# A change to a kernel

A Trainium2 kernel in raw Bass. Each change is traced through the code before it is run; then its result is given, and at the end why.

## The inputs

From the reference program:

~~~python
D_MODEL = 1024
BATCH = 1
SEQ = 512
DEPTH = 2
N_A_LAYERS = DEPTH // 2
N_B_LAYERS = DEPTH - N_A_LAYERS
CONV_WIDTH = 3
N_HEADS = 16
HEAD_DIM = D_MODEL // N_HEADS
N_KV_HEADS = 4
GQA_GROUP = N_HEADS // N_KV_HEADS
CMP_BLOCK = 32
CMP_STRIDE = 16
CMP_HIDDEN = 4 * HEAD_DIM
SEL_BLOCK = 64
SEL_TOP = 16
WINDOW = 512
Q_BLOCK = 128
N_EXPERTS = 16
N_GROUPS = 4
EXPERTS_PER_GROUP = N_EXPERTS // N_GROUPS
TOP_K = 2
D_FF_EXPERT = D_MODEL // 2
ALPHA = (2 * DEPTH) ** 0.25
BETA = (8 * DEPTH) ** -0.25
LN_EPS = 1e-5
NEG = -1e30
FORCE = 1e9
kernel_name = "hybrid_shortconv_nsa_yoco_moe"
_drawn_inputs = setup_inputs
def setup_inputs(seed: int = 0) -> dict:
    key = jax.random.key(seed)
    ks = jax.random.split(key, 24)
    f32 = jnp.float32
    D = D_MODEL
    nrm = lambda k, shape, s: jax.random.normal(k, shape, f32) * s
    gate_pattern = jnp.repeat(jnp.array([0.0, 0.0, 1.0, 0.0, 0.0, 1.0], f32), D)
    return {
        "x": nrm(ks[0], (BATCH, SEQ, D), 1.0),
        "c": nrm(ks[1], (BATCH, D), 1.0),
        "ada_w": nrm(ks[2], (DEPTH, D, 6 * D), 0.1 * D ** -0.5),
        "ada_b": gate_pattern[None, :] + nrm(ks[3], (DEPTH, 6 * D), 0.02),
        "ln_g": 1.0 + nrm(ks[4], (DEPTH, 2, D), 0.02),
        "ln_b": nrm(ks[5], (DEPTH, 2, D), 0.02),
        "conv_w_in": nrm(ks[6], (N_A_LAYERS, D, 3 * D), D ** -0.5),
        "conv_w": nrm(ks[7], (N_A_LAYERS, CONV_WIDTH, D), CONV_WIDTH ** -0.5),
        "conv_b": nrm(ks[8], (N_A_LAYERS, D), 0.02),
        "conv_w_out": nrm(ks[9], (N_A_LAYERS, D, D), BETA * D ** -0.5),
        "w_kv": nrm(ks[10], (D, 6 * N_KV_HEADS * HEAD_DIM), D ** -0.5),
        "cmp_pe": nrm(ks[11], (2, CMP_BLOCK, HEAD_DIM), 0.02),
        "cmp_w1": nrm(ks[12], (2, CMP_BLOCK * HEAD_DIM, CMP_HIDDEN), (CMP_BLOCK * HEAD_DIM) ** -0.5),
        "cmp_b1": nrm(ks[13], (2, CMP_HIDDEN), 0.02),
        "cmp_w2": nrm(ks[14], (2, CMP_HIDDEN, HEAD_DIM), CMP_HIDDEN ** -0.5),
        "cmp_b2": nrm(ks[15], (2, HEAD_DIM), 0.02),
        "w_qg": nrm(ks[16], (N_B_LAYERS, D, N_HEADS * HEAD_DIM + 3 * N_HEADS), D ** -0.5),
        "b_g": nrm(ks[17], (N_B_LAYERS, 3 * N_HEADS), 0.02),
        "w_o": nrm(ks[18], (N_B_LAYERS, N_HEADS * HEAD_DIM, D), BETA * (N_HEADS * HEAD_DIM) ** -0.5),
        "router_w": nrm(ks[19], (D, N_EXPERTS), D ** -0.5),
        "router_bias": nrm(ks[20], (N_EXPERTS,), 0.01),
        "w_gu": nrm(ks[21], (DEPTH, N_EXPERTS, D, 2 * D_FF_EXPERT), D ** -0.5),
        "w_down": nrm(ks[22], (DEPTH, N_EXPERTS, D_FF_EXPERT, D), BETA * D_FF_EXPERT ** -0.5),
    }
def setup_inputs(seed=0):
    import zlib
    import numpy as np
    out = dict(_drawn_inputs(seed))
    spreads = {}
    factors = {'cmp_pe': 13.681, 'cmp_b1': 5.288, 'cmp_b2': 4.704, 'b_g': 26.675}
    for name, (base, spread) in spreads.items():
        noise = np.random.default_rng([zlib.crc32(name.encode()), seed]).standard_normal(out[name].shape)
        drawn = base * np.exp(spread * noise) if base else spread * noise
        out[name] = __import__('jax').numpy.asarray(drawn.astype(out[name].dtype))
    for name, factor in factors.items():
        out[name] = (out[name] * factor).astype(out[name].dtype)
    return out
~~~

## The kernel

This version passes the check below. Parts that the changes do not touch are left out, as marked.

~~~python
from contextlib import ExitStack
import concourse.bass as bass
from concourse import mybir
F32 = mybir.dt.float32
F32R = mybir.dt.float32r
BF16 = mybir.dt.bfloat16
U32 = mybir.dt.uint32
ALU = mybir.AluOpType
ACT = mybir.ActivationFunctionType
AX_X = mybir.AxisListType.X
P = 128
BANK = 512
D = 1024
SEQ = 512
DEPTH = 2
KD = D // P
TT = SEQ // P
NH, HD, NKV = 16, 64, 4
GQA = NH // NKV
NCMP, CMP_STRIDE, CMP_BLOCK = 31, 16, 32
NE, NG, EPG, FF = 16, 4, 4, 512
# ... lines 22 to 25 left out
NRAW = 6
NSPLIT = 3
NADA = 4
CAP = 128
# ... lines 30 to 43 stand in the diff
            for i in range(2) for kh in range(2)]
    qw = [w_qg[0].rearrange("(k p) n -> p k n", p=P)[:, :, g * 2 * P:(g + 1) * 2 * P] for g in range(NKV)]
    ow = [cols4(w_o[0], kh, n * BANK) for n in range(2) for kh in range(2)]
    B_CONV = 0
    B_COUT = B_CONV + len(conv_in)
# ... lines 49 to 58 left out
    with ExitStack() as ctx:
# ... lines 60 to 64 left out
        def at(name, shape, dt, offset):
            return nc.alloc_sbuf_tensor_at(name, shape, dt, offset=offset)
# ... lines 67 to 73 left out
        class Count:
            pool = {}
            def __init__(self, name, total=0):
                if name not in Count.pool:
                    Count.pool[name] = [sem(name), 0]
                self.sem, self.base = Count.pool[name]
                Count.pool[name][1] += total
            def at(self, value):
                return self.sem, self.base + value
# ... lines 83 to 87 left out
        KB = 1024
        X0 = region(16416)
        U0 = region(32 * KB)
        V0 = region(32 * KB)
        S0 = region(40 * KB + 128)
        A0 = region(12 * KB)
        rows = at("rows", [P, 3, D], F32, A0)
        ident = new("ident", [P, P], F32)
        identb = new("identb", [P, P], BF16)
        ones_col = new("ones_col", [P, 1], F32)
# ... lines 98 to 100 left out
        small = new("small", [P, P], F32)
        silu_c = new("silu_c", [P, KD], F32)
# ... lines 103 to 110 left out
        acol = new("acol", [P, KD], F32)
        bcol = new("bcol", [P, KD], F32)
        rbias = new("rbias", [P, NE], F32)
        xt = at("xt", [P, TT, D], F32, X0)
        z = at("z", [P, 4, SEQ + 2], F32, X0)
        ct = at("ct", [P, 4, SEQ], F32, X0 + 4 * (SEQ + 2) * 4)
        u_hi = at("u_hi", [P, KD, SEQ], F32R, U0)
        u_lo = at("u_lo", [P, KD, SEQ], F32R, U0 + 16 * KB)
        u_t = at("u_t", [P, KD, SEQ], F32, U0 + 16 * KB)
        v_hi = at("v_hi", [P, KD, SEQ], F32R, V0)
        v_lo = at("v_lo", [P, KD, SEQ], F32R, V0 + 16 * KB)
        ada = at("ada", [P, NADA, D], F32, S0)
        acc = at("acc", [P, 2, D], F32, S0 + 16 * KB)
        bias0 = at("bias0", [P, D], F32, S0 + 24 * KB)
        modrow = at("modrow", [P, D], F32, S0 + 28 * KB)
# ... lines 126 to 135 stand in the diff
        hi_done, lo_done, blk_used = sem("hi_done"), sem("lo_done"), sem("blk_used")
        x_in = sem("x_in")
        small_clear, small_in, small_t, small_ready = (sem("small_clear"), sem("small_in"),
                                                       sem("small_t"), sem("small_ready"))
        silu_ready = sem("silu_ready")
        const_step, const_v = sem("const_step"), sem("const_v")
# ... lines 142 to 146 left out
        stored = sem("stored")
# ... lines 148 to 156 stand in the diff
        def row_slot(key):
            return ROW_SLOT[key[0], key[2]]
        def row_count(key):
            return sum(row_slot(k) == row_slot(key) for k in row_plan[:R[key]])
        def row(key):
            return rows[:, row_slot(key), :]
        def wait_row(eng, key):
            eng.wait_ge(row_in[row_slot(key)], 16 * (row_count(key) + 1))
        def row_free(eng, *keys):
            for key in keys:
                eng.sem_inc(row_used[row_slot(key)], 1)
        def load_block(sp, b, src):
            if b >= NRAW:
                sp.wait_ge(blk_used, b - NRAW + 1)
            sp.dma_start(shape_block(raw[:, b % NRAW, :], src), src).then_inc(raw_in[b % NRAW], 16)
        def split_hi(act, b):
            act.wait_ge(raw_in[b % NRAW], 16 * (b // NRAW + 1))
            if b >= NSPLIT:
                act.wait_ge(blk_used, b - NSPLIT + 1)
            nc.scalar.activation(w_hi[:, b % NSPLIT, :], raw[:, b % NRAW, :], ACT.Copy).then_inc(hi_done, 1)
        def split_lo(dve, b):
            dve.wait_ge(hi_done, b + 1)
            s = b % NRAW
            nc.vector.tensor_tensor(w_lo[:, s, :], raw[:, s, :], w_hi[:, b % NSPLIT, :].bitcast(F32),
                                    ALU.subtract).then_inc(lo_done, 1)
        def mm3(o, lh, ll, rh, rl, start, stop):
            nc.tensor.matmul(o, lh, rl, start=start, stop=False)
            nc.tensor.matmul(o, ll, rh, start=False, stop=False)
            return nc.tensor.matmul(o, lh, rh, start=False, stop=stop)
# ... lines 186 to 190 left out
        def small_loads(eng):
            eng.wait_ge(small_clear, 1)
            half_swap = cmp_pe.rearrange("i (a h) d -> (i a) h d", h=2)
            for dst, src in (
                    (small_rows[C_CW:C_CW + 24, :], conv_w[0].rearrange("w (k p) -> (w k) p", p=P)),
# ... lines 196 to 207 stand in the diff
            pool.wait_ge(const_step, 2)
            nc.gpsimd.affine_select(out=ident[:], in_=ident[:], compare_op=ALU.not_equal, fill=1.0, base=0,
                                    pattern=[[-1, P]], channel_multiplier=1).then_inc(const_step, 1)
# ... lines 211 to 224 left out
        class AdaPass:
            def __init__(self, j0, j1, ring, accs, bias, row_, n_ring, n_acc):
                self.j0, self.j1, self.ring, self.accs, self.bias, self.row = j0, j1, ring, accs, bias, row_
                self.n_ring, self.n_acc = n_ring, n_acc
                n = j1 - j0
                self.loaded = [Count(f"ada{j0}_in{i}", 16 * n * KD // n_ring) for i in range(n_ring)]
                self.cleared = Count("ada_cleared", n if bias is None else 1)
# ... lines 232 to 238 stand in the diff
            n = j - s.j0
# ... lines 240 to 252 left out
        def mod_store(pool, s, j):
            pool.wait_ge(*s.row_made.at(2 * (j - s.j0 + 1)))
            row_ap = s.row[0:1, (j - s.j0) % s.n_acc, :] if s.bias is None else s.row[0:1, :]
            pool.dma_start(scratch["mods"][j:j + 1, :], row_ap).then_inc(s.stored.sem, 16)
        def mod_stored(pool, j):
            s = ada_a if j < ada_a.j1 else ada_b2
            pool.wait_ge(*s.stored.at(16 * (j - s.j0 + 1 if j < ada_a.j1 else 4)))
# ... lines 260 to 274 left out
        def ada_macs(dve, s, t0, n):
            for t in range(t0, min(t0 + n, (s.j1 - s.j0) * KD)):
# ... lines 277 to 280 left out
                if k == 0:
# ... lines 282 to 287 stand in the diff
                nc.vector.scalar_tensor_tensor(out=a, in0=s.ring[:, t % s.n_ring, :], scalar=silu_c[:, k:k + 1],
                                               in1=a if k or s.bias is None else s.bias[:], op0=ALU.mult,
                                               op1=ALU.add).then_inc(s.mac.sem, 1)
        def mod_sums(pe, s, j, banks):
            n = j - s.j0
            pe.wait_ge(*s.mac.at((n + 1) * KD))
            if n >= 1:
                pe.wait_ge(*s.row_made.at(2 * n))
            for h in range(2):
                m = nc.tensor.matmul(banks[h][0:1, :], ones_col[:, 0:1],
                                     s.accs[:, n % s.n_acc, h * BANK:(h + 1) * BANK], start=True, stop=True)
            m.then_inc(s.summed.sem, 1)
        def mod_rows(act, s, j, banks):
            n = j - s.j0
            act.wait_ge(*s.summed.at(n + 1))
            if n >= 1:
                act.wait_ge(*s.stored.at(16 * n))
            dst = s.row[0:1, n % s.n_acc, :] if s.bias is None else s.row[0:1, :]
            for h in range(2):
                nc.scalar.activation(dst[:, h * BANK:(h + 1) * BANK], banks[h][0:1, :],
                                     ACT.Copy).then_inc(s.row_made.sem, 1)
        class Turn:
            def __init__(self, ready=None, banks=(4, 5, 6, 7), split=True):
                self.banks = banks
                self.ready = ready or Count("turn_ready", TT)
                self.turned = Count("turn_turned", 2 * TT)
                self.hi, self.lo = Count("turn_hi", 2 * TT), Count("turn_lo", 2 * TT * split)
        def turn_pe(pe, s, src, i):
            pe.wait_ge(*s.ready.at(i + 1))
            for h in range(2):
                n = 2 * i + h
                if n >= 4:
                    pe.wait_ge(*s.lo.at(n - 3))
                for q in range(4):
                    t = nc.tensor.transpose(bank[s.banks[n % 4]][:, q * P:(q + 1) * P],
                                            src[:, (4 * h + q) * P:(4 * h + q + 1) * P], ident[:])
                t.then_inc(s.turned.sem, 1)
        def turn_act(act, s, dst_hi, i):
            for h in range(2):
                n = 2 * i + h
                act.wait_ge(*s.turned.at(n + 1))
                nc.scalar.activation(dst_hi[:, 4 * h:4 * h + 4, i * P:(i + 1) * P],
                                     bank[s.banks[n % 4]][:].rearrange("p (k t) -> p k t", k=4),
                                     ACT.Copy).then_inc(s.hi.sem, 1)
# ... lines 332 to 370 left out
        def turn_dve(dve, s, dst_hi, dst_lo, i):
            for h in range(2):
                n = 2 * i + h
                dve.wait_ge(*s.hi.at(n + 1))
                part = (slice(None), slice(4 * h, 4 * h + 4), slice(i * P, (i + 1) * P))
                nc.vector.tensor_tensor(dst_lo[part], bank[s.banks[n % 4]][:].rearrange("p (k t) -> p k t", k=4),
                                        dst_hi[part].bitcast(F32), ALU.subtract).then_inc(s.lo.sem, 1)
# ... lines 378 to 384 left out
            m = nc.vector.scalar_tensor_tensor(out=u, in0=row(("mod", l, sc)), scalar=1.0, in1=xt[:, i, :],
                                               op0=ALU.add, op1=ALU.mult)
            link(dve, dve_n, dve_step, m)
            m = nc.vector.tensor_tensor(u, u, row(("mod", l, sh)), ALU.add).then_inc(s.ready.sem, 1)
# ... lines 389 to 430 left out
        def norm_last_dve(dve, s, i):
# ... lines 432 to 441 left out
            nc.vector.scalar_tensor_tensor(out=xt[:, i, :], in0=xt[:, i, :], scalar=ln_mv[:, i, 3:4],
# ... lines 443 to 455 stand in the diff
                    pe.wait_ge(lo_done, b + 1)
                    if kh == 0:
                        free(n)
                    wh = w_hi[:, b % NSPLIT, :].rearrange("p (k n) -> p k n", k=4)
# ... lines 460 to 462 left out
                    for i in range(TT):
                        if n == 1 and kh == 0 and i == TT - 1:
                            pe.wait_ge(*moes[0].pre.at(1))
                        for kk in range(4):
                            k = 4 * kh + kk
                            t = slice(i * P, (i + 1) * P)
                            m = mm3(bank[s.banks[4 * n + i]][:], v_hi[:, k, t], v_lo[:, k, t], wh[:, kk, :], wl[:, kk, :],
# ... lines 470 to 475 stand in the diff
                wait_row(dve, ln.gate)
            if i < TT - 1:
                dve.wait_ge(*s.mm.at((TT - 1) * n + i + 1))
# ... lines 479 to 486 left out
                                           op0=ALU.mult, op1=ALU.add).then_inc(s.res.sem, 1)
# ... lines 488 to 529 stand in the diff
                        for m in range(4):
                            conv_product(act, g, m)
# ... lines 532 to 539 stand in the diff
                            act.wait_ge(conv_z, q + 1)
                            nc.scalar.activation(ct[:, m, :], z[:, m, 2:2 + SEQ], ACT.Identity,
                                                 bias=small[:, C_CB + q:C_CB + q + 1],
                                                 scale=small[:, C_CW + 16 + q:C_CW + 17 + q]).then_inc(conv_t, 1)
                    if part == 2:
                        for m in range(4):
                            q = 4 * half + m
# ... lines 547 to 567 stand in the diff
                        conv_product(dve, g, m)
# ... lines 569 to 575 stand in the diff
                            q = 4 * half + m
# ... lines 577 to 585 left out
                if kh == 1 and part == 2:
                    for m in range(4):
                        q = 4 * half + m
# ... lines 589 to 594 stand in the diff
            split_hi(act, b0 + 2 + NSPLIT)
# ... lines 596 to 602 left out
        def front_dve(dve, s, proj, b0, times):
            l, ln = s.l, s.ln0
            split_lo(dve, b0 + NSPLIT)
            dve.wait_ge(*s.logit.at(1))
# ... lines 607 to 613 stand in the diff
            link(dve, dve_n, dve_step, nc.vector.scalar_tensor_tensor(out=bcol[:], in0=sc, scalar=1.0, in1=b,
                                                                      op0=ALU.add, op1=ALU.mult))
            nc.vector.tensor_tensor(bcol[:], bcol[:], sh, ALU.add).then_inc(s.pre.sem, 1)
            nc.vector.tensor_tensor(rws[:], rw[:], bc(acol[:], [P, KD, NE], 2), ALU.mult).then_inc(s.pre.sem, 1)
            dve.wait_ge(*s.pre.at(2))
# ... lines 619 to 633 stand in the diff
            for i in range(TT):
                proj_residual(dve, proj, ln, 0, i)
            split_lo(dve, b0 + 2 + NSPLIT)
            for i in range(TT):
# ... lines 638 to 642 left out
                if i == TT - 1:
# ... lines 644 to 656 stand in the diff
                                     scratch["mods"][mod_order.index((l, SH2)), :], ln_g[l, 0], ln_b[l, 0],
                                     ln_g[l, 1], ln_b[l, 1])):
# ... lines 659 to 665 stand in the diff
                pool.wait_ge(*s.pre.at(5))
# ... lines 667 to 692 left out
        def rnew(name, shape, dt=F32):
# ... lines 694 to 696 left out
            here = rat[0]
# ... lines 698 to 707 stand in the diff
        oh1 = rnew("oh1", [P, TT, NE])
# ... lines 709 to 724 left out
        class Moe:
# ... lines 726 to 732 stand in the diff
                self.listed, self.logit = Count("moe_listed", 3), Count("moe_logit", 2)
# ... lines 734 to 746 left out
        moes = [Moe(l) for l in range(DEPTH)]
        def bc(ap, shape, axis):
            return ap.unsqueeze(axis).to_broadcast(shape)
        def router_pe(pe, s, proj, i):
# ... lines 751 to 757 left out
            for k in range(KD):
                if k % 4 == 0:
                    pe.wait_ge(*s.turn.hi.at(2 * i + k // 4 + 1))
                m = nc.tensor.matmul(o, u_t[:, k, t], rws[:, k, :], start=False, stop=(k == KD - 1))
# ... lines 762 to 768 stand in the diff
# ... lines 769 to 774 left out
        def route_dve(dve, s):
            def go(ins):
                link(dve, dve_n, dve_step, ins)
            V = nc.vector
            full, grp = [P, TT, NE], [P, TT, NG]
            dve.wait_ge(*s.logit.at(2))
            lg = bank[s.proj_banks[4]][:, 0:TT * NE].rearrange("p (i e) -> p i e", e=NE)
            go(V.tensor_reduce(col[:, 0, :], lg, AX_X, ALU.max))
            V.tensor_tensor(aff[:], lg, bc(col[:, 0, :], full, 2), ALU.subtract).then_inc(s.exp_in.sem, 1)
# ... lines 784 to 917 left out
        def step_load(sp, s, pair, p, first=0, last=False):
# ... lines 919 to 948 left out
        def expert_pe(pe, s, pair, p, last=False):
# ... lines 950 to 983 left out
        def expert_act(act, s, pair, p, last=False):
# ... lines 985 to 1013 left out
        def expert_dve(dve, s, pair, p, last=False):
# ... lines 1015 to 1297 left out
        HC = 2
# ... lines 1299 to 1539 left out
        SCALE = HD ** -0.5
# ... lines 1541 to 1970 left out
        def att_pool(pool):
# ... lines 1972 to 1987 left out
            pool.dma_start(vb2[:], cmp_b2[1].partition_broadcast(P)).then_inc(att_in, 16)
            pool.dma_start(bg[:], b_g[0].partition_broadcast(P)).then_inc(att_in, 16)
            pool.wait_ge(fl_made, 2)
# ... lines 1991 to 1996 stand in the diff
# ... lines 1997 to 2013 left out
            sp.wait_ge(*ada_b2.stored.at(16 * 4))
            for i in range(TT):
                sp.dma_start(xt[:, i, :], scratch["x"][i * P:(i + 1) * P, :]).then_inc(x_back, 16)
# ... lines 2017 to 2027 stand in the diff
                sp.dma_start(scratch[f"y{l}"][(NE - 1) * CAP:NE * CAP, :], x[0, 0:CAP, :]).then_inc(stored, 16)
# ... lines 2029 to 2034 left out
            for i in range(TT):
                sp.wait_ge(*norms[1, 1].done.at(i + 1))
                sp.dma_start(out[0, i * P:(i + 1) * P, :], xt[:, i, :]).then_inc(stored, 16)
            sp.wait_ge(stored, 16 * (TT + DEPTH))
# ... lines 2039 to 2068 stand in the diff
            att_act(act)
            moe_act(act, moes[1])
        @block.vector
        def _(dve):
            nc.vector.memset(small_rows[:], 0.0).then_inc(small_clear, 1)
# ... lines 2074 to 2092 stand in the diff
            front_dve(dve, moes[0], cout, B_COUT, 1)
            moe_dve(dve, moes[0])
            att_dve(dve)
# ... lines 2096 to 2112 stand in the diff
            moe_pe(pe, moes[1], wo)
# ... lines 2114 to 2126 left out
    scratch = {name: nc.dram_tensor(f"scratch_{name}", shape, F32, kind="Internal").ap() for name, shape in
               (("mods", (6 * DEPTH, D)), ("u0", (SEQ, D)), ("u1", (SEQ, D)),
                ("y0", (NE * CAP, D)), ("y1", (NE * CAP, D)), ("x", (SEQ, D)))}
# ... lines 2130 to 2132 left out
~~~

## The check

Each version is built for the chip and then run in the instruction-level simulator with its race detector on. The run must end, and the outputs must be finite and agree with the reference within bounds. A version can fail by a data race, a semaphore race, a deadlock, NaN or inf, wrong values, a read of memory that it has not written, or a refusal by the build. The simulator fills memory that was never written with NaN and refuses most reads of bytes that still belong to an earlier tile. The race detector takes semaphore waits and drains, with what follows from them, as order. Queue order serves between TensorE's matmuls and transposes, except in the row-tile case below; on another engine it does not order a compute instruction's write after an earlier compute instruction's read, whatever the distance. It also counts as data races, when nothing orders them, two engines on one PSUM bank and 32-partition quadrant, reads included; two matmuls from different row tiles of one tiling mode into one bank and quadrant; and two Pool instructions in which different Q7 cores both read or both write the same 16 partitions, the cores being counted from each operand's start partition. A wait on an engine's compute instruction covers its earlier compute instructions. Most reads of SBUF or PSUM bytes last written under another tensor's name are refused, padding included.

## Change 1, to the kernel above

~~~diff
--- before.py
+++ after.py
@@ -30,14 +30,14 @@
 LIMIT = CAP
 EBLK = 6
 SH1, SC1, G1, SH2, SC2, G2 = range(6)
-C_CW, C_CB, C_B1, C_B2, C_C, C_PE, C_PES = 0, 24, 32, 36, 37, 45, 77
+C_CW, C_CB, C_B1, C_B2, C_PE, C_PES, C_AB = 0, 24, 32, 36, 45, 77, 109
 def hybrid_trunk(nc, x, c, ada_w, ada_b, ln_g, ln_b, conv_w_in, conv_w, conv_b, conv_w_out,
                  w_kv, cmp_pe, cmp_w1, cmp_b1, cmp_w2, cmp_b2, w_qg, b_g, w_o,
                  router_w, router_bias, w_gu, w_down, out, scratch):
     def cols4(w, kh, c0):
         return w.rearrange("(k p) n -> p k n", p=P)[:, 4 * kh:4 * kh + 4, c0:c0 + BANK]
-    conv_in = [cols4(conv_w_in[0], kh, part * D + half * BANK)
-               for half in range(2) for part in (1, 2, 0) for kh in range(2)]
+    conv_order = [(0, 0), (1, 0), (0, 1), (1, 1)] + [(g, kh) for g in range(2, 6) for kh in range(2)]
+    conv_in = [cols4(conv_w_in[0], kh, (1, 2, 0)[g % 3] * D + g // 3 * BANK) for g, kh in conv_order]
     conv_out = [cols4(conv_w_out[0], kh, n * BANK) for n in range(2) for kh in range(2)]
     kv = [cols4(w_kv, kh, g * BANK) for g in range(3) for kh in range(2)]
     cmp1 = [cmp_w1[i].rearrange("(k p) n -> p k n", p=P)[:, 8 * kh:8 * kh + 8, :]
@@ -126,10 +126,12 @@
         ada2 = at("ada2", [P, NADA, D], F32, w_lo_at)
         acc2 = at("acc2", [P, 4, D], F32, X0)
         us = at("us", [P, 2, D], F32, S0 + 32 * KB)
-        arow = at("arow", [P, D], F32, S0)
-        brow = at("brow", [P, D], F32, S0 + 4 * KB)
-        mod_r = at("mod_r", [6 * KD, P], F32, S0 + 21 * KB)
-        ytmp = at("ytmp", [P, 2, BANK], F32, S0 + 17 * KB)
+        arow = at("arow", [P, D], F32, U0)
+        brow = at("brow", [P, D], F32, U0 + 4 * KB)
+        ytmp = at("ytmp", [P, 2, BANK], F32, U0 + 8 * KB)
+        mod_r = at("mod_r", [6 * KD, P], F32, U0 + 12 * KB)
+        mod_w = at("mod_w", [P, 4, 4, BANK], F32, V0)
+        c_rows = at("c_rows", [KD, P], F32, S0 + 28 * KB)
         small_rows = at("small_rows", [P, P], F32, U0)
         bank = [ctx.enter_context(nc.psum_tensor(f"bank{i}", [P, BANK], F32)) for i in range(8)]
         raw_in = [sem(f"raw_in{i}") for i in range(NRAW)]
@@ -148,9 +150,9 @@
         x_full = sem("x_full")
         row_plan = []
         for l in range(DEPTH):
-            row_plan += [("mod", l, SC1), ("mod", l, SH1), ("mod", l, SC2), ("g", l, 0), ("b", l, 0), ("mod", l, G1),
-                         ("mod", l, G2), ("g", l, 1), ("b", l, 1)]
-        ROW_SLOT = {("mod", SC1): 1, ("mod", SH1): 2, ("mod", SC2): 0, ("g", 0): 1, ("b", 0): 2, ("mod", G1): 0,
+            row_plan += [("mod", l, SC1), ("mod", l, SH1)] if l else []
+            row_plan += [("mod", l, G1), ("g", l, 0), ("b", l, 0), ("mod", l, G2), ("g", l, 1), ("b", l, 1)]
+        ROW_SLOT = {("mod", SC1): 1, ("mod", SH1): 2, ("g", 0): 1, ("b", 0): 2, ("mod", G1): 0,
                     ("mod", G2): 0, ("g", 1): 1, ("b", 1): 2}
         mod_order = [(l, v) for l in range(DEPTH) for v in (SC1, SH1, G1, SC2, SH2, G2)]
         R = {k: i for i, k in enumerate(row_plan)}
@@ -196,12 +198,14 @@
                     (small_rows[C_CB:C_CB + 8, :], conv_b[0].rearrange("(k p) -> k p", p=P)),
                     (small_rows[C_B1:C_B1 + 4, :], cmp_b1.rearrange("i (h p) -> (i h) p", p=P)),
                     (small_rows[C_B2:C_B2 + 1, 0:HD], cmp_b2[0:1, :]),
-                    (small_rows[C_C:C_C + KD, :], c[0].rearrange("(k p) -> k p", p=P)),
+                    (small_rows[C_AB:C_AB + KD, :], ada_b[0, SC1 * D:(SC1 + 1) * D].rearrange("(k p) -> k p", p=P)),
+                    (small_rows[C_AB + KD:C_AB + 2 * KD, :],
+                     ada_b[0, SH1 * D:(SH1 + 1) * D].rearrange("(k p) -> k p", p=P)),
                     (small_rows[C_PE:C_PE + 32, :], cmp_pe.rearrange("i (a h) d -> (i a) (h d)", h=2)),
                     (small_rows[C_PES:C_PES + 32, 0:HD], half_swap[:, 1, :]),
                     (small_rows[C_PES:C_PES + 32, HD:P], half_swap[:, 0, :])):
                 eng.dma_start(dst, src).then_inc(small_in, 16)
-        N_SMALL = 8
+        N_SMALL = 9
         def constants(pool):
             nc.gpsimd.memset(ident[:], 0.0).then_inc(const_step, 1)
             nc.gpsimd.memset(ones_b[:], 1.0).then_inc(const_step, 1)
@@ -232,7 +236,88 @@
                 self.bias_in, self.mac = Count(f"ada{j0}_bias_in", 16 * n), Count("ada_mac", n * KD)
                 self.summed, self.row_made, self.stored = (Count("mod_sum", n), Count("mod_row", 2 * n),
                                                            Count("mod_stored", 16 * n))
-        ada_a = AdaPass(0, 8, ada, acc, bias0, modrow, NADA, 2)
+        c_in = Count("moe_y_out0", 16)
+        x_in2 = Count("moe_u_out0", 16)
+        pro_in = [Count(f"ada8_in{i}", 32) for i in range(4)]
+        pro_mac, pro_cols, pro_col_made = Count("ada_mac", 4 * KD), Count("mod_sum", 4), Count("mod_row", 4)
+        pro_turned, pro_act, pro_lo = Count("turn_turned", KD), Count("turn_hi", 20), Count("turn_lo", KD)
+        PRO_BANK = ((3, 2), (7, 7))
+        def pro_load(sp, n):
+            h, v, part = n // 4, (SC1, SH1)[n // 2 % 2], n % 2
+            if n >= 4:
+                sp.wait_ge(*pro_mac.at(4 * (n - 3)))
+            sp.dma_start(mod_w[:, n % 4, :, :],
+                         ada_w[0, 4 * part * P:4 * (part + 1) * P, v * D + h * BANK:v * D + (h + 1) * BANK]
+                         .rearrange("(k p) n -> p k n", p=P)).then_inc(pro_in[n % 4].sem, 16)
+        def pro_macs(dve, n):
+            h, v, part = n // 4, n // 2 % 2, n % 2
+            a = acc[:, v, h * BANK:(h + 1) * BANK]
+            dve.wait_ge(*pro_in[n % 4].at(16 * (n // 4 + 1)))
+            for kk in range(4):
+                k = 4 * part + kk
+                if k == 0:
+                    m = nc.vector.tensor_scalar(a, mod_w[:, n % 4, kk, :], silu_c[:, 0:1], None, ALU.mult)
+                else:
+                    dve.wait_ge(*pro_mac.at(4 * n + kk))
+                    m = nc.vector.scalar_tensor_tensor(out=a, in0=mod_w[:, n % 4, kk, :], scalar=silu_c[:, k:k + 1],
+                                                       in1=a, op0=ALU.mult, op1=ALU.add)
+                m.then_inc(pro_mac.sem, 1)
+        def pro_cols_pe(pe, h, v):
+            pe.wait_ge(*pro_mac.at(16 + 16 if h else 8 * v + 8))
+            if h:
+                pe.wait_ge(*pro_act.at(12))
+            for q in range(4):
+                m = nc.tensor.matmul(bank[PRO_BANK[h][v]][:, 4 * v + q:4 * v + q + 1],
+                                     acc[:, v, (4 * h + q) * P:(4 * h + q + 1) * P], ones_col[:, 0:1], start=True,
+                                     stop=True)
+            m.then_inc(pro_cols.sem, 1)
+        def pro_cols_dve(dve, h, v):
+            dve.wait_ge(*pro_cols.at(4 if h else v + 1))
+            o, ks = bank[PRO_BANK[h][v]][:, 4 * v:4 * v + 4], slice(4 * h, 4 * h + 4)
+            b = small[:, C_AB + KD * v + 4 * h:C_AB + KD * v + 4 * h + 4]
+            if v == 0:
+                m = nc.vector.scalar_tensor_tensor(out=acol[:, ks], in0=o, scalar=1.0, in1=b, op0=ALU.add, op1=ALU.add)
+            else:
+                m = nc.vector.tensor_tensor(bcol[:, ks], o, b, ALU.add)
+            m.then_inc(pro_col_made.sem, 1)
+        def pro_turn_pe(pe, h):
+            if h == 0:
+                pe.wait_ge(x_in, 16)
+            else:
+                pe.wait_ge(*x_in2.at(16))
+                pe.wait_ge(*pro_act.at(4))
+            for k in range(4 * h, 4 * h + 4):
+                for i in range(TT):
+                    t = nc.tensor.transpose(bank[4 + k % 4][:, i * P:(i + 1) * P], xt[:, i, k * P:(k + 1) * P], ident[:])
+                t.then_inc(pro_turned.sem, 1)
+        def pro_copy_act(act):
+            for k in range(4, KD):
+                act.wait_ge(*pro_turned.at(k + 1))
+                nc.scalar.activation(u_t[:, k, :], bank[4 + k % 4][:], ACT.Copy).then_inc(pro_act.sem, 1)
+        def pro_scale_act(act, h):
+            act.wait_ge(*pro_col_made.at(2 * h + 1))
+            for k in range(4 * h, 4 * h + 4):
+                if h == 0:
+                    act.wait_ge(*pro_turned.at(k + 1))
+                    src = bank[4 + k % 4][:]
+                else:
+                    act.wait_ge(*pro_act.at(8 + k - 3))
+                    src = u_t[:, k, :]
+                nc.scalar.activation(u_t[:, k, :], src, ACT.Copy, scale=acol[:, k:k + 1]).then_inc(pro_act.sem, 1)
+        def pro_hi_act(act, h):
+            act.wait_ge(*pro_col_made.at(2 * h + 2))
+            for k in range(4 * h, 4 * h + 4):
+                act.wait_ge(*pro_act.at(12 * h + k % 4 + 1))
+                nc.scalar.activation(u_hi[:, k, :], u_t[:, k, :], ACT.Identity, bias=bcol[:, k:k + 1]
+                                     ).then_inc(pro_act.sem, 1)
+        def pro_lo_dve(dve, h):
+            dve.wait_ge(*pro_col_made.at(2 * h + 2))
+            for k in range(4 * h, 4 * h + 4):
+                dve.wait_ge(*pro_act.at(12 * h + 4 + k % 4 + 1))
+                nc.vector.scalar_tensor_tensor(out=u_lo[:, k, :], in0=u_t[:, k, :], scalar=bcol[:, k:k + 1],
+                                               in1=u_hi[:, k, :].bitcast(F32), op0=ALU.add, op1=ALU.subtract
+                                               ).then_inc(pro_lo.sem, 1)
+        ada_a = AdaPass(2, 8, ada, acc, bias0, modrow, NADA, 2)
         ada_b2 = AdaPass(8, 12, ada2, acc2, None, acc2, NADA, 4)
         def ada_loads(pool, s, j):
             l, v = mod_order[j]
@@ -282,6 +367,8 @@
                     dve.wait_ge(*s.bias_in.at(16 * (j + 1)))
                     if s.bias is not None and j >= s.n_acc:
                         dve.wait_ge(*s.summed.at(j - s.n_acc + 1))
+                    if s.bias is not None and j == 0:
+                        dve.wait_ge(*pro_cols.at(4))
                 if t:
                     dve.wait_ge(*s.mac.at(t))
                 a = s.accs[:, j % s.n_acc, :]
@@ -443,13 +530,13 @@
                                            in1=row(("b", s.l, s.w)), op0=ALU.mult, op1=ALU.add).then_inc(s.done.sem, 1)
         norms = {(l, w): Norm(l, w) for l in range(DEPTH) for w in range(2)}
         turn_u, turn_moe0, turn_x, turn_q, turn_moe1 = (
-            Turn(), Turn(norms[0, 0].norm, (0, 1, 2, 3), False), Turn(norms[0, 1].norm), Turn(None, (2, 3, 6, 7)),
+            None, Turn(norms[0, 0].norm, (0, 1, 2, 3), False), Turn(norms[0, 1].norm), Turn(None, (2, 3, 6, 7)),
             Turn(norms[1, 0].norm, (0, 1, 2, 7), False))
         class Proj:
             def __init__(self, tag, b0, banks):
                 self.banks = banks
                 self.b0, self.mm, self.res = b0, Count("proj_mm", 2 * (TT - 1)), Count("proj_gated", 2 * TT)
-        def proj_pe(pe, s, b0, free):
+        def proj_pe(pe, s, b0, free, between):
             for n in range(2):
                 for kh in range(2):
                     b = b0 + 2 * n + kh
@@ -470,6 +557,8 @@
                                     start=(k == 0), stop=(k == KD - 1))
                         if kh == 1 and i < TT - 1:
                             m.then_inc(s.mm.sem, 1)
+                        if n == 0 and kh == 1 and i == 1:
+                            between()
                     m.then_inc(blk_used, 1)
         def proj_residual(dve, s, ln, n, i):
             if n == 0 and i == 0:
@@ -488,42 +577,59 @@
         conv_c, conv_z, conv_t, conv_v, conv_hi, conv_lo = (sem("conv_" + n) for n in ("c", "z", "t", "v", "hi", "lo"))
         cout = Proj("cout", B_COUT, range(8))
         N_CIN = len(conv_in)
-        MACS_FIRST, MACS_SLOT = 16, 4
+        MACS = (0, 0, 6, 4, 4, 4, 6, 6, 6, 2, 2, 2)
+        SUM_AT = {5: 2, 6: 3, 8: 4, 9: 5}
+        def conv_bank(g, m):
+            return bank[4 + m if g == 1 else m]
         def conv_product(eng, g, m):
             if m < 3:
                 eng.wait_ge(conv_mm, 3 * g + m + 1)
             else:
-                eng.wait_ge(blk_used, 2 * g + 2)
+                eng.wait_ge(blk_used, conv_order.index((g, 1)) + 1)
         def conv_pe(pe):
             for b in range(N_CIN):
-                g, kh = b // 2, b % 2
-                if b >= 3 and b % 2 == 1:
-                    mod_sums(pe, ada_a, (b + 1) // 2, bank[4:6])
+                g, kh = conv_order[b]
+                if b in SUM_AT:
+                    if b == 5:
+                        pe.wait_ge(conv_z, 4)
+                    mod_sums(pe, ada_a, SUM_AT[b], bank[4:6])
                 pe.wait_ge(lo_done, b + 1)
                 wh = w_hi[:, b % NSPLIT, :].rearrange("p (k n) -> p k n", k=4)
                 wl = w_lo[:, b % NRAW, :].rearrange("p (k n) -> p k n", k=4)
                 for m in range(4):
-                    if kh == 0 and g >= 1:
-                        pe.wait_ge((conv_c, conv_z, conv_v)[(g - 1) % 3], 4 * ((g - 1) // 3) + m + 1)
+                    if kh == 0 and g >= 2:
+                        last = 0 if g == 2 else g - 1
+                        pe.wait_ge((conv_c, conv_z, conv_v)[last % 3], 4 * (last // 3) + m + 1)
+                    if g == 1 and kh == 0:
+                        pe.wait_ge(*pro_act.at(8 + m + 1))
+                        if m == 3:
+                            pe.wait_ge(*pro_col_made.at(4))
                     for kk in range(4):
                         k = 4 * kh + kk
+                        if b in (0, 2) and m == 0:
+                            pe.wait_ge(*pro_lo.at(k + 1))
                         c_ = slice(m * P, (m + 1) * P)
-                        mm = mm3(bank[m][:], wh[:, kk, c_], wl[:, kk, c_], u_hi[:, k, :], u_lo[:, k, :],
+                        mm = mm3(conv_bank(g, m)[:], wh[:, kk, c_], wl[:, kk, c_], u_hi[:, k, :], u_lo[:, k, :],
                                  start=(k == 0), stop=(k == KD - 1))
                     if kh == 1 and m < 3:
                         mm.then_inc(conv_mm, 1)
+                    if b == 0 and m == 1:
+                        pro_turn_pe(pe, 1)
+                    if b == 1 and m == 1:
+                        pro_cols_pe(pe, 1, 0)
+                        pro_cols_pe(pe, 1, 1)
                 mm.then_inc(blk_used, 1)
-            mod_sums(pe, ada_a, 7, bank[4:6])
             def free(n):
                 if n == 0:
                     pe.wait_ge(conv_v, 2 * 4)
                     pe.wait_ge(conv_lo, 2 * 4)
                 else:
-                    pe.wait_ge(*ada_a.row_made.at(16))
-            proj_pe(pe, cout, B_COUT, free)
+                    pe.wait_ge(*ada_a.row_made.at(12))
+            mod_sums(pe, ada_a, 6, bank[4:6])
+            proj_pe(pe, cout, B_COUT, free, lambda: mod_sums(pe, ada_a, 7, bank[4:6]))
         def conv_act(act):
             for b in range(N_CIN):
-                g, kh = b // 2, b % 2
+                g, kh = conv_order[b]
                 half, part = g // 3, g % 3
                 if kh == 1:
                     if part == 0:
@@ -532,8 +638,8 @@
                             if half:
                                 act.wait_ge(conv_lo, m + 1)
                             else:
-                                act.wait_ge(*turn_u.turned.at(2 * TT))
-                            nc.scalar.activation(ct[:, m, :], bank[m][:], ACT.Copy).then_inc(conv_c, 1)
+                                act.wait_ge(*pro_turned.at(KD))
+                            nc.scalar.activation(ct[:, m, :], conv_bank(g, m)[:], ACT.Copy).then_inc(conv_c, 1)
                     if part == 1:
                         for m in range(4):
                             q = 4 * half + m
@@ -547,21 +653,23 @@
                             act.wait_ge(conv_v, q + 1)
                             nc.scalar.activation(v_hi[:, q, :], ct[:, m, :], ACT.Copy).then_inc(conv_hi, 1)
                 split_hi(act, b + NSPLIT)
-                if b >= 3 and b % 2 == 1:
-                    mod_rows(act, ada_a, (b + 1) // 2, bank[4:6])
-                    mod_store(act, ada_a, (b + 1) // 2)
-            mod_rows(act, ada_a, 7, bank[4:6])
-            mod_store(act, ada_a, 7)
+                if b in SUM_AT:
+                    mod_rows(act, ada_a, SUM_AT[b], bank[4:6])
+                    mod_store(act, ada_a, SUM_AT[b])
+            for j in (6, 7):
+                mod_rows(act, ada_a, j, bank[4:6])
+                mod_store(act, ada_a, j)
         def conv_dve(dve):
             for b in range(N_CIN):
-                g, kh = b // 2, b % 2
+                g, kh = conv_order[b]
                 half, part = g // 3, g % 3
+                ada_macs(dve, ada_a, sum(MACS[:b]), MACS[b])
                 if kh == 1 and part == 1:
                     for m in range(4):
                         q = 4 * half + m
                         conv_product(dve, g, m)
                         dve.wait_ge(conv_c, q + 1)
-                        nc.vector.tensor_tensor(z[:, m, 2:2 + SEQ], ct[:, m, :], bank[m][:], ALU.mult
+                        nc.vector.tensor_tensor(z[:, m, 2:2 + SEQ], ct[:, m, :], conv_bank(g, m)[:], ALU.mult
                                                 ).then_inc(conv_z, 1)
                 if kh == 1 and part == 2:
                     for m in range(4):
@@ -569,7 +677,6 @@
                         nc.vector.tensor_tensor(ct[:, m, :], ct[:, m, :], bank[m][:], ALU.mult
                                                 ).then_inc(conv_v, 1)
                 split_lo(dve, b + NSPLIT)
-                ada_macs(dve, ada_a, MACS_FIRST + MACS_SLOT * b, MACS_SLOT)
                 if kh == 1 and part == 1:
                     for tap in (1, 0):
                         for m in range(4):
@@ -589,6 +696,7 @@
                         dve.wait_ge(conv_hi, q + 1)
                         nc.vector.tensor_tensor(v_lo[:, q, :], ct[:, m, :], v_hi[:, q, :].bitcast(F32),
                                                 ALU.subtract).then_inc(conv_lo, 1)
+            ada_macs(dve, ada_a, sum(MACS), 6 * KD - sum(MACS))
         def front_act(act, s, b0):
             for b in range(b0, b0 + 2):
                 split_hi(act, b + NSPLIT)
@@ -607,7 +715,7 @@
             nc.vector.tensor_copy(mod_cols[:].rearrange("p i k -> p (i k)"), bank[s.proj_banks[7]][:, 0:6 * KD]
                                   ).then_inc(s.pre.sem, 1)
             dve.wait_ge(*s.pre.at(1))
-            dve.wait_ge(*s.pre_in.at(16 * 9))
+            dve.wait_ge(*s.pre_in.at(16 * 10))
             sc, sh, g, b = (mod_cols[:, i, :] for i in range(4))
             link(dve, dve_n, dve_step, nc.vector.scalar_tensor_tensor(out=acol[:], in0=sc, scalar=1.0, in1=g,
                                                                       op0=ALU.add, op1=ALU.mult))
@@ -619,15 +727,13 @@
             link(dve, dve_n, dve_step, nc.vector.tensor_tensor(rwb[:], rw[:], bc(bcol[:], [P, KD, NE], 2), ALU.mult))
             nc.vector.tensor_reduce(rwb_sum[:], rwb[:].rearrange("p k e -> p e k"), AX_X, ALU.add
                                     ).then_inc(s.rwb_made.sem, 1)
-            wait_row(dve, ("mod", l, SC2))
             wait_row(dve, ("g", l, 0))
             wait_row(dve, ("b", l, 0))
-            nc.vector.scalar_tensor_tensor(out=arow[:], in0=row(("mod", l, SC2)), scalar=1.0, in1=row(("g", l, 0)),
+            nc.vector.scalar_tensor_tensor(out=arow[:], in0=us[:, 1, :], scalar=1.0, in1=row(("g", l, 0)),
                                            op0=ALU.add, op1=ALU.mult).then_inc(s.pre.sem, 1)
             link(dve, dve_n, dve_step, nc.vector.scalar_tensor_tensor(
-                out=us[:, 0, :], in0=row(("mod", l, SC2)), scalar=1.0, in1=row(("b", l, 0)), op0=ALU.add, op1=ALU.mult))
+                out=us[:, 0, :], in0=us[:, 1, :], scalar=1.0, in1=row(("b", l, 0)), op0=ALU.add, op1=ALU.mult))
             dve.wait_ge(*s.pre.at(4))
-            row_free(dve, ("mod", l, SC2))
             nc.vector.tensor_tensor(brow[:], us[:, 0, :], brow[:], ALU.add).then_inc(s.pre.sem, 1)
             dve.wait_ge(x_back, 16 * TT * times)
             split_lo(dve, b0 + 1 + NSPLIT)
@@ -644,13 +750,17 @@
                     row_free(dve, ln.gate)
             norm_coef(dve, ln, TT - 1)
             split_lo(dve, b0 + 3 + NSPLIT)
+        def front_rows_pool(pool, s):
+            l = s.l
+            row_load(pool, ("mod", l, G1))
+            row_load(pool, ("g", l, 0))
+            row_load(pool, ("b", l, 0))
+            mod_stored(pool, mod_order.index((l, SC2)))
+            pool.dma_start(us[:, 1, :], scratch["mods"][mod_order.index((l, SC2)), :].partition_broadcast(P)
+                           ).then_inc(s.pre_in.sem, 16)
         def front_pool(pool, s):
             l = s.l
-            for v in (SC2, SH2):
-                mod_stored(pool, mod_order.index((l, v)))
-            row_load(pool, ("mod", l, SC2))
-            row_load(pool, ("g", l, 0))
-            row_load(pool, ("b", l, 0))
+            mod_stored(pool, mod_order.index((l, SH2)))
             pool.dma_start(brow[:], scratch["mods"][mod_order.index((l, SH2)), :].partition_broadcast(P)
                            ).then_inc(s.pre_in.sem, 16)
             for i, src in enumerate((scratch["mods"][mod_order.index((l, SC2)), :],
@@ -659,7 +769,6 @@
                 pool.dma_start(mod_r[KD * i:KD * (i + 1), :], src.rearrange("(k p) -> k p", p=P)).then_inc(s.pre_in.sem, 16)
             pool.dma_start(rw[:], router_w.rearrange("(k p) n -> p k n", p=P)).then_inc(s.pre_in.sem, 16)
             pool.dma_start(rbias[:], router_bias.partition_broadcast(P)).then_inc(s.pre_in.sem, 16)
-            row_load(pool, ("mod", l, G1))
             for i in range(TT):
                 u = us[:, i % 2, :]
                 pool.wait_ge(*s.ln0.norm.at(i + 1))
@@ -698,10 +807,10 @@
             rat[0] += (n * (2 if dt == BF16 else 4) + 31) // 32 * 32
             assert rat[0] <= S0 + 30 * KB
             return at(name, shape, dt, here)
-        rw = at("rw", [P, KD, NE], F32, S0 + 30 * KB)
-        rws = at("rws", [P, KD, NE], F32, S0 + 30 * KB + 512)
-        rwb = at("rwb", [P, KD, NE], F32, S0 + 30 * KB + 1024)
-        rwb_sum = at("rwb_sum", [P, NE], F32, S0 + 30 * KB + 1536)
+        rw = at("rw", [P, KD, NE], F32, U0 + 13 * KB)
+        rws = at("rws", [P, KD, NE], F32, U0 + 13 * KB + 512)
+        rwb = at("rwb", [P, KD, NE], F32, U0 + 13 * KB + 1024)
+        rwb_sum = at("rwb_sum", [P, NE], F32, U0 + 13 * KB + 1536)
         aff = rnew("aff", [P, TT, NE])
         bia = rnew("bia", [P, TT, NE])
         tmp = rnew("tmp", [P, TT, NE])
@@ -726,7 +835,7 @@
             def __init__(self, l):
                 self.l, self.b0, self.ln, self.ln0 = l, B_MOE[l], norms[l, 1], norms[l, 0]
                 self.proj_banks = ((0, 1, 2, 3, 4, 5, 6, 7), (0, 1, 2, 7, 3, 4, 5, 6))[l]
-                self.pre_in, self.pre, self.u_made = Count("moe_pre_in", 16 * 9), Count("moe_pre", 5), Count("moe_u_made", 2 * TT)
+                self.pre_in, self.pre, self.u_made = Count("moe_pre_in", 16 * 10), Count("moe_pre", 5), Count("moe_u_made", 2 * TT)
                 self.u, self.y = scratch[f"u{l}"], scratch[f"y{l}"]
                 once = {n: Count("moe_" + n, 1) for n in ("rwb_made", "exp_in", "expd", "chose", "posd")}
                 self.rwb_made, self.exp_in, self.expd, self.chose, self.posd = once.values()
@@ -762,7 +871,7 @@
             if i == TT - 1:
                 m.then_inc(s.logit.sem, 1)
         def cols_pe(pe, s):
-            pe.wait_ge(*s.pre_in.at(16 * 9))
+            pe.wait_ge(*s.pre_in.at(16 * 10))
             nc.tensor.transpose(bank[s.proj_banks[7]][:, 0:6 * KD], mod_r[:], ident[0:6 * KD, 0:6 * KD]
                                 ).then_inc(s.logit.sem, 1)
         def front_pe(pe, s, proj):
@@ -1991,6 +2100,7 @@
             pool.dma_start(wg[:], w_qg[0].rearrange("(k p) n -> p k n", p=P)[:, :, D:D + 3 * NH]).then_inc(wg_in, 16)
             attention_pool(pool)
             pool.wait_ge(att_v, 5 * KD)
+            front_rows_pool(pool, moes[1])
             front_pool(pool, moes[1])
         def att_sp(sp):
             load_block(sp, B_KVG[1] + 1, kv[3])
@@ -2017,11 +2127,20 @@
         block = ctx.enter_context(nc.Block())
         @block.sync
         def _(sp):
-            for i in range(TT):
-                sp.dma_start(xt[:, i, :], x[0, i * P:(i + 1) * P, :]).then_inc(x_in, 16)
-            sp.wait_ge(*ada_a.mac.at(12))
+            x_tiles = x[0].rearrange("(i p) d -> p i d", p=P)
+            pro_load(sp, 0)
+            pro_load(sp, 1)
+            sp.dma_start(xt[:, :, 0:BANK], x_tiles[:, :, 0:BANK]).then_inc(x_in, 16)
+            pro_load(sp, 2)
+            pro_load(sp, 3)
+            load_block(sp, 0, conv_in[0])
+            sp.dma_start(xt[:, :, BANK:D], x_tiles[:, :, BANK:D]).then_inc(x_in2.sem, 16)
+            load_block(sp, 1, conv_in[1])
+            for n in range(4, 8):
+                pro_load(sp, n)
             for b, src in enumerate(conv_in):
-                load_block(sp, b, src)
+                if b >= 2:
+                    load_block(sp, b, src)
             for b in range(4):
                 load_block(sp, B_COUT + b, conv_out[b])
             for l in range(DEPTH):
@@ -2039,30 +2158,30 @@
         @block.gpsimd
         def _(pool):
             constants(pool)
-            ada_loads(pool, ada_a, 0)
-            ada_loads(pool, ada_a, 1)
-            row_load(pool, ("mod", 0, SC1))
-            row_load(pool, ("mod", 0, SH1))
-            for j in range(2, 8):
+            pool.wait_ge(*pro_mac.at(28))
+            for j in range(2, 7):
                 ada_loads(pool, ada_a, j)
-            pool.wait_ge(*ada_a.stored.at(16 * 8))
+            front_rows_pool(pool, moes[0])
+            ada_loads(pool, ada_a, 7)
+            pool.wait_ge(blk_used, N_CIN)
             front_pool(pool, moes[0])
             moe_pool(pool, moes[0])
             att_pool(pool)
             moe_pool(pool, moes[1])
         @block.scalar
         def _(act):
+            act.dma_start(c_rows[:], c[0].rearrange("(k p) -> k p", p=P)).then_inc(c_in.sem, 16)
             small_loads(act)
-            act.wait_ge(small_ready, 1)
-            nc.scalar.activation(silu_c[:], small[:, C_C:C_C + KD], ACT.Silu).then_inc(silu_ready, 1)
-            mod_rows(act, ada_a, 0, bank[4:6])
-            mod_store(act, ada_a, 0)
-            mod_rows(act, ada_a, 1, bank[4:6])
-            mod_store(act, ada_a, 1)
-            for b in range(NSPLIT):
-                split_hi(act, b)
-            for i in range(TT):
-                turn_act(act, turn_u, u_hi, i)
+            act.wait_ge(small_t, 1)
+            nc.scalar.activation(silu_c[:], bank[0][:, 0:KD], ACT.Silu).then_inc(silu_ready, 1)
+            pro_scale_act(act, 0)
+            split_hi(act, 0)
+            pro_hi_act(act, 0)
+            split_hi(act, 1)
+            pro_copy_act(act)
+            split_hi(act, 2)
+            pro_scale_act(act, 1)
+            pro_hi_act(act, 1)
             conv_act(act)
             front_act(act, moes[0], B_COUT)
             moe_act(act, moes[0])
@@ -2074,19 +2193,28 @@
             nc.vector.memset(bias0[:], 0.0).then_inc(ada_a.cleared.sem, 1)
             nc.vector.memset(ones_col[:], 1.0).then_inc(const_v, 1)
             nc.vector.memset(eps_col[:], LN_EPS).then_inc(const_v, 1)
-            dve.wait_ge(small_t, 1)
-            nc.vector.tensor_copy(small[:], bank[0][:, 0:P]).then_inc(small_ready, 1)
             dve.wait_ge(silu_ready, 1)
-            ada_macs(dve, ada_a, 0, MACS_FIRST)
-            for b in range(NSPLIT):
-                split_lo(dve, b)
-            dve.wait_ge(x_in, 16 * TT)
-            for i in range(TT + 1):
-                if i < TT:
-                    modulate(dve, turn_u, 0, SC1, SH1, i)
-                if i >= 1:
-                    turn_dve(dve, turn_u, u_hi, u_lo, i - 1)
-            dve.wait_ge(*turn_u.turned.at(2 * TT))
+            pro_macs(dve, 0)
+            pro_macs(dve, 1)
+            dve.wait_ge(small_t, 2)
+            nc.vector.tensor_copy(small[:], bank[1][:, 0:P]).then_inc(small_ready, 1)
+            dve.wait_ge(small_ready, 1)
+            pro_cols_dve(dve, 0, 0)
+            pro_macs(dve, 2)
+            pro_macs(dve, 3)
+            pro_cols_dve(dve, 0, 1)
+            split_lo(dve, 0)
+            pro_lo_dve(dve, 0)
+            for n in range(4, 6):
+                pro_macs(dve, n)
+            split_lo(dve, 1)
+            for n in range(6, 8):
+                pro_macs(dve, n)
+            split_lo(dve, 2)
+            pro_cols_dve(dve, 1, 0)
+            pro_cols_dve(dve, 1, 1)
+            pro_lo_dve(dve, 1)
+            dve.wait_ge(*pro_turned.at(KD))
             nc.vector.memset(z[:, :, 0:2], 0.0).then_inc(const_v, 1)
             dve.wait_ge(const_v, 3)
             conv_dve(dve)
@@ -2096,17 +2224,18 @@
             moe_dve(dve, moes[1])
         @block.tensor
         def _(pe):
+            pe.wait_ge(const_step, 3)
+            pe.wait_ge(*c_in.at(16))
+            nc.tensor.transpose(bank[0][:, 0:KD], c_rows[:], ident[0:KD, 0:KD]).then_inc(small_t, 1)
             pe.wait_ge(const_step, N_CONST)
             pe.wait_ge(small_in, 16 * N_SMALL)
-            nc.tensor.transpose(bank[0][:, 0:P], small_rows[:], ident[:]).then_inc(small_t, 1)
+            nc.tensor.transpose(bank[1][:, 0:P], small_rows[:], ident[:]).then_inc(small_t, 1)
             pe.wait_ge(const_v, 2)
-            mod_sums(pe, ada_a, 0, bank[4:6])
-            mod_sums(pe, ada_a, 1, bank[4:6])
-            pe.wait_ge(*ada_a.row_made.at(4))
-            for i in range(TT):
-                turn_pe(pe, turn_u, us[:, i % 2, :], i)
+            pro_turn_pe(pe, 0)
+            pro_cols_pe(pe, 0, 0)
+            pro_cols_pe(pe, 0, 1)
             pe.wait_ge(small_ready, 1)
-            pe.wait_ge(*turn_u.lo.at(2 * TT))
+            pe.wait_ge(*pro_col_made.at(2))
             conv_pe(pe)
             moe_pe(pe, moes[0], cout)
             att_pe(pe)
~~~

### Trace

1. Hunks in order.
   - Constants: `C_C` goes and `C_AB`=109 comes; `conv_order` interleaves groups 0 and 1.
   - Layout: `arow`, `brow`, `ytmp`, `mod_r` and `rw`..`rwb_sum` move to U0; `mod_w` is at V0, `c_rows` at S0+28K.
   - Row plan: layer 0 loses SC1/SH1 and both layers lose SC2.
   - Small loads: 9 DMAs.
   - `pro_*` helpers: they use `mod_w`, `acc`, banks 2-7, `acol`, `bcol`, `u_t`, `u_hi`, `u_lo` and reused Count semaphores. `ada_a` starts at 2.
   - `ada_macs`, `turn_u`, `proj_pe(between)`.
   - conv_pe/act/dve: new schedule, group 1 on banks 4-7.
   - front_dve/pool: SC2 row in `us[:,1,:]`, `pre_in` at 160.
   - The five engine programs.

2. Small vectors. `C_AB`=109 follows C_PES 77+32 and ends at 125, under 128 rows. The list has conv_w, conv_b, b1, b2, two ada_b and three cmp_pe DMAs: 9, matching `N_SMALL`. `c_rows` is [8,128] and its transpose goes to bank 0 columns 0:8. PE waits `const_step` 3, which is the printed `affine_select` increment; later constant steps are left out. ACT reads bank 0 after `small_t` 1, and DVE reads bank 1 after 2. Conv writes bank 0 only after `pro_col_made.at(2)`, which follows silu_c and the macs. `modrow` over `c_rows` is written much later, behind `summed`.

3. `pro_macs`. Op (n,kk) with k > 0 waits `pro_mac` 4n+kk, exactly the number issued before it; the `tensor_scalar` at k = 0 has no such wait and starts a fresh slice of `acc`. Slot reuse: n=4 waits 4, n=7 waits 16, so that slot's four reads are complete. `pro_in` reaches 16, then 32. Total 32 = 4*KD. `mod_w` is 4*4*512*4 = 32 KiB, exactly V0. `v_hi` is written only after `conv_v`, behind all macs on DVE.

4. Column sums. `acc` slice [128,128] as stationary and `ones_col` as moving give out [128,1], the sum over partitions for channel chunk 4h+q. For h=0 the banks are 3 and 2, with waits 8 and 16. For h=1 the expression `16 + 16 if h else 8*v+8` gives 32. Could the two sums sharing bank 7 damage each other? Each is four single start matmuls on separate columns, and the Trainium skill's PSUM page says the first-matmul flag clears bits, not data, so both stay. DVE reads bank 7 after `pro_cols` 4; PE's next write there (b=1, m=3) waits `pro_col_made.at(4)`. For h=0, PE writes bank 2 only after `pro_mac` 16, whose macs DVE issues after its read of bank 3; the banks differ as well. The DVE op has one PSUM input.

5. `pro_act` values on ACT: scale h0 gives 1-4, hi h0 5-8, copy 9-12, scale h1 13-16, hi h1 17-20. Waits: hi uses 12h+1..4, giving 1-4 and 13-16; scale h1 uses 8+k-3, giving 9-12; lo uses 5-8 and 17-20. All match. `u_lo` and `u_t` share bytes: does DVE overwrite `u_t` before ACT has read it? Lo for k waits the hi of the same k, and DVE's own in-place read has the same element addresses. `u_hi` overlays `small_rows`, whose transpose precedes `small_ready` and therefore `pro_col_made` 2. The result is x*(1+sc)+sh, split as before. The scale is a [P,1] pointer on a Copy, an operand the ScalarE pages allow.

6. Banks 4-7. `pro_turn_pe(1)` waits `pro_act` 4, after the four h0 reads. Conv group 1 kh 0 waits 9+m, after copy 4+m. Bank 7 also gets the column sums after `pro_act` 12. Group 0 stays open on banks 0-3 meanwhile, so no start matmul touches an open bank.

7. Prologue cycle hunt.
   - PE b=0 needs `lo_done` 1 and `pro_lo` 1-4; DVE gives both before macs 4.
   - PE then turns h1 after m=1. ACT copies and splits block 2.
   - PE b=1 m=1 needs `pro_mac` 32. DVE's path there holds only `split_lo(1)`, fed by `split_hi(1)` before the copies.
   - PE m=3 needs `pro_col_made` 4, after `split_lo(2)`, fed by `split_hi(2)`, whose raw block SP loads after `pro_mac` 16.
   - b=2 waits `pro_lo` 5-8, which follow `pro_act` 17-20. No cycle.

8. Conv indices. b=2 gives `conv_mm` 1-3 and b=3 gives 4-6, so 3g+m+1 holds. The m=3 waits are `blk_used` 3 and 4. Bank release: g=2 waits `conv_c` m+1, g=3 `conv_v` m+1, g=4 `conv_c` 5+m, g=5 `conv_z` 5+m. Each is the last reader of bank m. `z` and `ct` overlay `xt`, and both first writes wait `pro_turned` 8.

9. Macs against sums. Cumulative macs after b=2..11: 6,10,14,18,24,30,36,38,40,42, then 48.
   - Sums at b=5,6,8,9 need 8,16,24,32, available from DVE iterations 3,5,6,8.
   - Accumulator reuse: t=16 (iteration 5) waits sum 1, which PE makes at b=5 after `conv_z` 4 from iteration 3. t=24 waits 2 (b=6), t=32 in iteration 8 waits 3 (b=8), t=40 in iteration 11 waits 4 (b=9).
   - At b=6 PE waits `row_made` 2 from the end of ACT iteration 5, which needs `conv_v` 4, which needs block 5 done: earlier than b=6.
   - b=8 waits ACT iteration 6, whose `split_hi(9)` needs `blk_used` 7; b=9 waits ACT iteration 8, which needs `blk_used` 9. Both closed.
   - The sum for 6 needs 40 macs, from iteration 10. The sum for 7, between block 13's matmuls, needs 48; DVE's tail waits on nothing later from PE. `free(1)` waits 12 = 2*6 rows.
   - The first `ada_a` write of `acc` waits `pro_cols` 4, covering PE's reads.

10. Does another caller of `proj_pe` lack `between`? Its body waits `moes[0].pre`, so it is written for `cout`; the attention projection's code is left out and unchanged. `between` writes banks 4 and 5 while n=0 uses 0-3.

11. Reused Counts. `pro_*` are constructed before `ada_a`, `ada_b2` and the Turns, so base 0 is theirs, and later bases include totals 32, 4, 4, 8, 20, 8. Can ACT's `mod_row` increments precede DVE's four? ACT's need a `mod_sums`, which PE issues after waiting `pro_col_made` 4. `c_in` and `x_in2` are used once, before any MoE traffic.

12. Front, layer 0. `pre_in`: us 1, brow 1, mod_r 6, rw 1, rbias 1 = 10, so 160. U0 sizes: arow 0-4K, brow 4-8K, ytmp 8-12K, mod_r 12-12.5K, rw to rwb_sum 13-14.6K, below `u_t` at 16K. Could `brow` land on `u_hi` while conv reads it? `pool.wait_ge(blk_used, N_CIN)` comes first. DVE's `arow` follows `logit` 1, behind the same wait. `us[:,1,:]` is untouched in layer 0 until its DMA, and DVE reads it under that name. Pool issues `ada_loads(7)` after the SC2 row is stored (ACT iteration 6) and before the `blk_used` wait, so the tail macs are fed.

13. Rows. Slot order per layer still equals the plan: G1 0, g0 1, b0 2, G2 0, g1 1, b1 2. The load, wait and free of SC2 vanish together, and `modulate` now serves only layer 1.

14. Layer 1: `us[:,1,:]` and U0 0-14.6K are written after `att_v` 5*KD. Which attention tensors occupy them is left out; the old front wrote other bytes behind that same wait, so this stays a residual risk, not a finding.

15. Weighing: no printed line gives a race, a cycle or a wrong count. The riskiest new access is front data in U0 over `u_hi`, closed in layer 0 by `pool.wait_ge(blk_used, N_CIN)`; next is bank 7's sums, closed by `pro_col_made.at(4)`. The unseen attention overlays carry the remaining doubt. The forecast is a pass.

Verdict before the run: it passes the check (chance of passing: 77 in 100).

### Result

The version failed with a data race.

~~~text
RaceCondition: Single-core race (core 0)
WRITE(oneh_130) without proper synchronization with prior op READ(modrow_83) that updates mod_stored to 96, but this WRITE only waited on mod_stored >= 80. The prior op is SDMA packets on HWDGE queue of Activation (qActDynamicHW) engines 0 (#15 on engine 0).
Prior Instruction I-1687 : ACT DMACopy wait:S[mod_row]>=16 out=[dt.float32@scratch_mods_set+7168:[[1024, 1], [1, 1024]]] in=[dt.float32@modrow_83_set:[[1024, 1], [1, 1024]]] queue=qActDynamicHW mode=Copy oob_is_err=True cce_op=AluOpType.bypass single_packet=False ant_dge_precooked=True  update:S[mod_stored]+=16
Current Instruction I-3825 : DVE TensorTensor out=[dt.bfloat16@oneh_130_set+512:[[1024, 128], [1, 512]]] in=[dt.float32@slots_63_set:[[128, 128], [0, 4], [1, 128]], dt.float32@posm_129_set+4:[[64, 128], [1, 4], [0, 128]]] op=AluOpType.is_equal  update:S[moe_oh_made]++1
~~~

## Trying a fix

The prior operation is the last store of `ada_a`: `mods` row 7 (offset 7168), read from `modrow`, raising `mod_stored` to 96, that is 16 times six rows. The current operation is the DVE write of `oneh`, which likely reuses bytes from S0 + 28 KB. Its order reaches only 80, matching `mod_rows` for row 7, which waits for five earlier stores. The change deleted `pool.wait_ge(*ada_a.stored.at(16 * 8))` before `front_pool`; the remaining waits for SC2, SH2 and G2 count only 32, 48 and 64. A repair must order later users of these bytes after 96. Restoring the Pool wait there would hold back the front loads until row 7, which PE now sums inside the projection. A wait in `front_dve` avoids that: its `split_lo` already waits for `split_hi(B_COUT + NSPLIT)`, behind the last `mod_store` on ACT. It precedes the norms and routing, so Pool's norm waits inherit it.

~~~diff
--- before.py
+++ after.py
@@ -712,4 +712,6 @@
             l, ln = s.l, s.ln0
             split_lo(dve, b0 + NSPLIT)
+            if l == 0:
+                dve.wait_ge(*ada_a.stored.at(16 * 6))
             dve.wait_ge(*s.logit.at(1))
             nc.vector.tensor_copy(mod_cols[:].rearrange("p i k -> p (i k)"), bank[s.proj_banks[7]][:, 0:6 * KD]
~~~

DVE now waits for all 96 counts before any layer 0 routing write, so the read of `modrow` is ordered before `oneh`. The wait adds no cycle, because the store is issued on ACT before the split that DVE already awaited. Later `ada_b2` increments follow this wait. No space or total changes. The remaining doubt is a second fault hidden behind this one, above all layer 1's front data in U0 over unseen attention tensors. Chance of passing: 77 in 100.

The patched version passed the check.

The run confirms that a wait for 96 on DVE orders the store before the routing writes and closes no cycle; the patched version was not run on a chip. It cures the fault and keeps the new schedule. DVE's projection residuals now wait for row 7's store too. That `oneh` reuses `modrow`'s bytes, and that Pool's norm waits inherit the order, rests partly on left-out lines.

## Why change 1 failed

The rule that decides the case is in the Trainium skill's DMA page: only the full completion count shows that a DMA is done. Until then its source bytes may still be in use.

In the kernel before the change, Pool waited for all eight stores before `front_pool`. Its later loads feed `pre_in`, on which DVE waits, so routing followed every store. The new `pool.wait_ge(blk_used, N_CIN)` does not cover the last store.

A chip has the same missing order and could store a damaged SH1 row for layer 1. The store is issued well before, so a hit is unlikely; not run.

The trace in hindsight. Step 12 went wrong. It quoted the new `pool.wait_ge(blk_used, N_CIN)` and asked only whether it protected `u_hi`. It never asked what the deleted `pool.wait_ge(*ada_a.stored.at(16 * 8))` had protected. Step 13 treated the removal of the SC2 row's waits, but not this one, and step 9 stopped at `row_made` 12, which proves that the rows were made, not that the DMAs had read them.

Listing the waits on `mod_stored` would have shown the gap. The printed layout makes the overlay possible: `modrow` lies at `S0 + 28 * KB`, while `rnew` tensors may run up to `S0 + 30 * KB`. Step 2 looked at `modrow` only as a writer over `c_rows`, and not at its later overwriting. Step 15 therefore ranked the wrong accesses as riskiest. The mac totals of step 9 and the Count totals of step 11 hold.

To carry over. When a change deletes or narrows a wait on a DMA's completion count, find the DMAs it no longer covers and check that every later writer of their source bytes, including tensors under other names, and every later reader or writer of their destination bytes still follows the full count. A wait that the data was made does not cover the DMA that reads it.
